# A change to a kernel

A Trainium2 kernel in raw Bass. Each change is traced through the code before it is run; then its result is given, and at the end why.

## The inputs

From the reference program:

~~~python
D_MODEL = 1024
BATCH = 1
SEQ = 512
DEPTH = 1
CHUNK = 64
D_MIX = D_MODEL
D_GMLP = D_MIX // 2
GMLP_GROUPS = 4
GMLP_GROUP_DIM = D_GMLP // GMLP_GROUPS
GMLP_BLOCK = 128
D_SB = D_MIX - D_GMLP
SB_HEADS = 8
SB_HEAD_DIM = D_SB // SB_HEADS
SB_QBLOCK = 128
N_EXPERTS = 64
TOP_K = 8
N_GROUPS = 8
TOPK_GROUPS = 4
D_EXPERT = D_MODEL // 4
D_SHARED = D_EXPERT
ROUTED_SCALE = 2.5
EPS = 1e-6
D_IN = 2 * D_GMLP + 3 * D_SB
kernel_name = 'hybrid_gmlp_stickbreak_moe_block'
_drawn_inputs = setup_inputs
def setup_inputs(seed: int = 0) -> dict:
    key = jax.random.key(seed)
    ks = jax.random.split(key, 24)
    n = lambda k, shape, s: jax.random.normal(k, shape, jnp.float32) * s
    L, D, E, F = DEPTH, D_MODEL, N_EXPERTS, D_EXPERT
    return {
        'x': n(ks[0], (BATCH, SEQ, D), 1.0),
        'c': n(ks[1], (BATCH, D), 1.0),
        'w_ada': n(ks[2], (L, D, 6 * D), 0.5 * D ** -0.5),
        'b_ada': n(ks[3], (L, 6 * D), 0.02),
        'g_pre_mix': 1.0 + n(ks[4], (L, D), 0.02),
        'w_in': n(ks[5], (L, D, D_IN), D ** -0.5),
        'ln_sgu_g': 1.0 + n(ks[6], (L, D_GMLP), 0.02),
        'ln_sgu_b': n(ks[7], (L, D_GMLP), 0.02),
        'w_spatial': n(ks[8], (L, GMLP_GROUPS, GMLP_BLOCK, GMLP_BLOCK), GMLP_BLOCK ** -0.5),
        'b_spatial': 1.0 + n(ks[9], (L, GMLP_GROUPS, GMLP_BLOCK), 0.1),
        'g_branch': 1.0 + n(ks[10], (L, D_MIX), 0.02),
        'w_out': n(ks[11], (L, D_MIX, D), D_MIX ** -0.5),
        'g_post_mix': 1.0 + n(ks[12], (L, D), 0.02),
        'g_pre_ffn': 1.0 + n(ks[13], (L, D), 0.02),
        'w_router': n(ks[14], (L, D, E), D ** -0.5),
        'router_bias': n(ks[15], (L, E), 0.01),
        'w_gate': n(ks[16], (L, E, D, F), D ** -0.5),
        'w_up': n(ks[17], (L, E, D, F), D ** -0.5),
        'w_down': n(ks[18], (L, E, F, D), F ** -0.5),
        'ws_gate': n(ks[19], (L, D, D_SHARED), D ** -0.5),
        'ws_up': n(ks[20], (L, D, D_SHARED), D ** -0.5),
        'ws_down': n(ks[21], (L, D_SHARED, D), D_SHARED ** -0.5),
        'g_post_ffn': 1.0 + n(ks[22], (L, D), 0.02),
    }
def setup_inputs(seed=0):
    import zlib
    import numpy as np
    out = dict(_drawn_inputs(seed))
    spreads = {}
    factors = {'g_pre_mix': 3.143,
     'ln_sgu_g': 6.824,
     'ln_sgu_b': 7.047,
     'g_branch': 4.027,
     'g_post_mix': 3.784,
     'g_post_ffn': 8.0}
    for name, (base, spread) in spreads.items():
        noise = np.random.default_rng([zlib.crc32(name.encode()), seed]).standard_normal(out[name].shape)
        drawn = base * np.exp(spread * noise) if base else spread * noise
        out[name] = __import__('jax').numpy.asarray(drawn.astype(out[name].dtype))
    for name, factor in factors.items():
        out[name] = (out[name] * factor).astype(out[name].dtype)
    return out
~~~

## The kernel

This version passes the check below. Parts that the changes do not touch are left out, as marked.

~~~python
from contextlib import ExitStack
import concourse.bass as bass
from concourse import mybir
F32 = mybir.dt.float32
F32R = mybir.dt.float32r
BF16 = mybir.dt.bfloat16
I32 = mybir.dt.int32
ALU = mybir.AluOpType
ACT = mybir.ActivationFunctionType
AX_X = mybir.AxisListType.X
P = 128
D = 1024
T = 512
TT = T // P
KD = D // P
KH = KD // 2
# ... lines 17 to 28 left out
F = 256
KF = F // P
# ... lines 31 to 38 left out
SLOTS = 2
HC = 1024
DC = 512
def block_kernel(nc, x, c, w_ada, b_ada, g_pre_mix, w_in, ln_sgu_g, ln_sgu_b, w_spatial, b_spatial,
                 g_branch, w_out, g_post_mix, g_pre_ffn, w_router, router_bias, w_gate, w_up,
                 w_down, ws_gate, ws_up, ws_down, g_post_ffn, out):
    with ExitStack() as ctx:
        def sem(name):
            return ctx.enter_context(nc.semaphore(name))
        base = 16512
        def at(name, shape, dt, off):
            return nc.alloc_sbuf_tensor_at(name, shape, dt, offset=base + off)
        KB = 1024
        raw = at("raw", [P, SLOTS, 2, 2048], F32, 0)
        rawd = at("rawd", [P, SLOTS, KF, D], F32, 32 * KB)
        wdlo = at("wdlo", [P, SLOTS, KF, D], F32R, 32 * KB)
        wdhi = [at("wdhi0", [P, KF, DC], F32R, 116 * KB), at("wdhi1", [P, KF, DC], F32R, 189 * KB + 512)]
        acth = at("acth", [P, KF, P], F32R, 185 * KB)
        actl = at("actl", [P, KF, P], F32R, 188 * KB + 512)
        whi = at("whi", [P, SLOTS, 2, 2048], F32R, 48 * KB)
        wlo = [at("wlo0", [P, 2, 2048], F32R, 96 * KB), at("wlo1", [P, 2, 2048], F32R, 80 * KB)]
# ... lines 60 to 68 left out
        wraw = at("wraw", [P, 2, KH, 512], F32, 48 * KB)
        wphi = at("wphi", [P, 2, KH, 512], F32R, 64 * KB)
        wplo = at("wplo", [P, 2, KH, 512], F32R, 80 * KB)
# ... lines 72 to 82 left out
        wsd = at("wsd", [P, KF, D], F32, 40 * KB)
# ... lines 84 to 125 left out
        wsp = at("wsp", [P, GROUPS, P], F32, small0 + 1280)
        sq = at("sq", [P, T], F32, small0 + 1280)
        wspt = at("wspt", [P, GROUPS, P], F32, small0 + 3328)
        ident = small("ident", [P, P], F32)
        identb = small("identb", [P, P], BF16)
        ones = small("ones", [P, P], F32)
        ustrb = small("ustrb", [P, P], BF16)
        onesb = small("onesb", [P, P], BF16)
        iotab = small("iotab", [P, P], BF16)
        s_onehot = at("s_onehot", [P, TT, P], BF16, 186 * KB)
        sg = small("sg", [P, F], F32)
        act_s = small("act_s", [P, KF, P], F32)
        actt = at("actt", [P, KF, P], F32, 184 * KB)
        sht = at("sht", [P, 2, KF, P], F32, 64 * KB)
        ysh = [at(f"ysh{t}", [P, D], F32, (140, 172, 136, 176)[t] * KB) for t in range(TT)]
        c_col = small("c_col", [P, KD], F32)
        sc_col = small("sc_col", [P, KD], F32)
        a1c = small("a1c", [P, KD], F32)
        b1c = small("b1c", [P, KD], F32)
        bsc = small("bsc", [P, KD], F32)
        bsh = small("bsh", [P, KD], F32)
        gpm = small("gpm", [P, KD], F32)
        gb = small("gb", [P, KD], F32)
        bsp = small("bsp", [P, GROUPS], F32)
        rb = small("rb", [P, E], F32)
        wr = at("wr", [P, KD, E], F32, 190 * KB)
        stat = small("stat", [P, 6, TT], F32)
# ... lines 153 to 249 left out
        wo_o = sem("wo_o")
        wo_x = sem("wo_x")
        h2_ok = sem("h2_ok")
        h2_out = [sem(f"h2_out{s}") for s in range(2)]
        h2_tr = sem("h2_tr")
        h2_ev = sem("h2_ev")
# ... lines 256 to 266 left out
        count_mm = sem("count_mm")
        ext_ok = sem("ext_ok")
        start_mm = sem("start_mm")
        selx_ok = sem("selx_ok")
        over_mm = sem("over_mm")
        over_ok = sem("over_ok")
        fill_step = sem("fill_step")
        fill_ok = sem("fill_ok")
        gu_in = [[sem(f"gu_in{s}_{half}") for half in range(2)] for s in range(SLOTS)]
# ... lines 276 to 282 stand in the diff
        gather_go = sem("gather_go")
        scatter_go = sem("scatter_go")
        gathered = [sem(f"gathered{s}") for s in range(SLOTS)]
        ht_tr = sem("ht_tr")
        hthi_ok = sem("hthi_ok")
        htlo_ok = sem("htlo_ok")
        gu_mm = sem("gu_mm")
        silu_ok = sem("silu_ok")
        act_ok = sem("act_ok")
# ... lines 292 to 314 left out
        wd_v = w_down.rearrange("e (p k) n -> e p (k n)", k=KF)
        y_v = y_rows.rearrange("(t p r) n -> t p r n", r=TOPK, p=P)
        SC1, SH1, GA1, SC2, SH2, GA2 = 1, 0, 2, 4, 3, 5
        FIRST = 8
        ADA_SLOT = [0, 1, 2, 3, 4, 5, 0, 1] + [n % 2 for n in range(FIRST, 24)]
        def ada_piece(n):
            return n // 4, n % 4
        def ada_count(n):
            return ADA_SLOT[:n + 1].count(ADA_SLOT[n])
        CHUNKS = [SH1, SC1, GA1, SC2, SH2, GA2]
# ... lines 325 to 332 stand in the diff
        OV = 2 * BANK
        ZOFF = {3: 0, 2: 512, 0: 896, 1: 1024}
        ZW = {t: P * (t + 1) for t in range(TT)}
        AOFF = {j: ZOFF[TT - 1 - j] for j in range(TT)}
        AW = {j: T - P * j for j in range(TT)}
        ST_X, ST_VS, ST_V, ST_G, ST_S, ST_O = range(6)
        def after(i, s, d):
            n = s + d
            return i + n // 2, n % 2
        def num(i, s):
            return i * 2 + s
# ... lines 344 to 351 left out
        def _(sp):
            sp.dma_start(c_col[:, :], c.rearrange("(p k) -> p k", k=KD)).then_inc(c_in, 16)
            for t in range(TT):
                sp.dma_start(xs[:, t, :], x[t * P:(t + 1) * P, :]).then_inc(x_in[t], 16)
            def load_win(i):
                g, h = i // 2, i % 2
                sp.dma_start(wraw[:, i % 2], win_v[:, KH * h:KH * (h + 1), COLG[g]:COLG[g] + 512])\
                  .then_inc(win_first[i], 16)
            for n in range(4 * len(CHUNKS)):
# ... lines 361 to 364 left out
                if ADA_SLOTS <= n < FIRST:
                    sp.wait_ge(sh_mm, n - ADA_SLOTS + 1)
                elif n >= FIRST:
                    sp.wait_ge(ada_used, n - 5)
                if n == 16:
                    sp.wait_ge(row_ok, 1)
                    sp.dma_start(grow[:, :], g_pre_ffn.partition_broadcast(P)).then_inc(grow_in, 16)
                if n == 21:
                    sp.wait_ge(row_ok, 2)
                    sp.dma_start(grow[:, :], g_post_ffn.partition_broadcast(P)).then_inc(grow_in, 16)
                sp.dma_start(ada[ADA_SLOT[n]][:, :, :], ada_v[:, 2 * q:2 * q + 2, CHUNKS[g] * D:(CHUNKS[g] + 1) * D])\
                  .then_inc(ada_in[ADA_SLOT[n]], 16)
            sp.wait_ge(proj_mm, 4 * PIECES)
            for n in range(2 * KD):
                if n >= WO_RING:
                    sp.wait_ge(wohi_ok, n - WO_RING + 1)
                    sp.wait_ge(wolo_ok, n - WO_RING + 1)
                sp.dma_start(woraw[:, n % WO_RING], wo_v[:, n // 2, (n % 2) * 512:(n % 2 + 1) * 512])\
                  .then_inc(wo_in[n % WO_RING], 16)
            def load_half(e, s, half):
                cols = slice(half * HC, (half + 1) * HC)
                for m_, w in enumerate((wg_v, wu_v)):
                    sp.dma_start(raw[:, s, m_, cols], w[bass.ds(e, 1)].rearrange("e p f -> p (e f)")[:, cols])\
                      .then_inc(gu_in[s][half], 16)
            def load_gate_up(e, s):
                for half in range(2):
                    load_half(e, s, half)
            def load_down(e, s):
                sp.dma_start(rawd[:, s].rearrange("p k n -> p (k n)"), wd_v[bass.ds(e, 1)].rearrange("e p f -> p (e f)"))\
                  .then_inc(wd_in[s], 16)
            for t in range(TT):
                if t == TT - 1:
                    sp.wait_ge(wo_mm, TT)
                    load_gate_up(0, 0)
                    load_gate_up(1, 1)
                sp.wait_ge(h2_ok, t + 1)
                sp.dma_start(h_rows[t * P:(t + 1) * P, :], h2p[:, t % 2].rearrange("p k q -> p (k q)"))\
# ... lines 402 to 411 stand in the diff
            load_down(1, 1)
            split_done(1)
            load_gate_up(3, 1)
# ... lines 415 to 421 stand in the diff
                    refill(i, s, num(i, s))
            sp.wait_ge(over_ok, 1)
            m = sp.value_load(npair[0:1, 0:1], min_val=0, max_val=OVER // 2)
            with sp.If(m > 0):
                with sp.Fori(E // 2, m + E // 2) as i:
                    for s in range(SLOTS):
                        e = sp.value_load(eid[0:1, bass.ds(num(i, s), 1)], min_val=0, max_val=E - 1)
                        refill(i, s, e)
            for s in range(SLOTS):
                sp.wait_ge(scattered[s], m * 16 + 16 * (E // 2))
            for t in range(TT):
                for g in range(2):
                    sp.dma_start(yall[:, t, 4 * g:4 * g + 4], y_v[t][:, 4 * g:4 * g + 4]).then_inc(y_in[2 * t + g], 16)
            for t in range(TT):
                for hf in range(2):
                    cols = slice(hf * 512, (hf + 1) * 512)
                    sp.wait_ge(out_ok, 2 * t + hf + 1)
                    sp.dma_start(out[t * P:(t + 1) * P, cols], xs[:, t, cols]).then_inc(out_done, 16)
            sp.wait_ge(out_done, 16 * 2 * TT)
        @block.gpsimd
        def _(gp):
# ... lines 443 to 469 left out
            for i in range(1, PIECES + 1):
                if 2 <= i < PIECES:
# ... lines 472 to 475 left out
                    gp.dma_start(wraw[:, i % 2], win_v[:, KH * h:KH * (h + 1), COLG[g]:COLG[g] + 512])\
                      .then_inc(win_in[i % 2], 16)
                if i >= 1:
                    j = i - 1
                    gp.wait_ge(wphi_ok, j + 1)
                    gp.tensor_tensor(wplo[:, j % 2, KH // 2:], wraw[:, j % 2, KH // 2:],
                                     wphi[:, j % 2, KH // 2:].bitcast(F32), ALU.subtract).then_inc(wplo_pool, 1)
# ... lines 483 to 488 left out
            for j in range(2 * KD):
                gp.wait_ge(wohi_ok, j + 1)
                cols = slice((j % 2) * 512, (j % 2 + 1) * 512)
                gp.tensor_tensor(wolo[:, j // 2, cols], woraw[:, j % WO_RING], wohi[:, j // 2, cols].bitcast(F32),
                                 ALU.subtract).then_inc(wolo_ok, 1)
# ... lines 494 to 499 left out
            gp.dma_start(wsd[:, :, :], ws_down.rearrange("(p k) n -> p k n", k=KF)).then_inc(wsd_in, 16)
# ... lines 501 to 508 left out
            def gather(i, s):
                gp.wait_ge(idx_ok, num(i, s) + 1)
                if not (isinstance(i, int) and i == 0):
                    gp.wait_ge(ht_tr, num(i, s) - 1)
# ... lines 513 to 516 left out
            def scatter(i, s):
                gp.wait_ge(y_ok, num(i, s) + 1)
                gp.wait_ge(idxs_ok, num(i, s) + 1)
                gp.sem_inc(scatter_go, 1)
                gp.indirect_dma_start(out=y_rows, out_offset=bass.IndirectOffsetOnAxis(ap=idxs[s][:, 0:1], axis=0),
                                      in_=ysb[s][:, :], in_offset=None,
                                      bounds_check=last_routed, oob_is_err=False).then_inc(scattered[s], 16)
            def step_pool(i, s, late=True):
                if late:
                    scatter(*after(i, s, -3))
                gather(*after(i, s, 2))
# ... lines 528 to 538 stand in the diff
            gather(0, 1)
            gather(1, 0)
            step_pool(0, 1, late=False)
            step_pool(1, 0, late=False)
            gp.wait_ge(over_ok, 1)
            n = gp.value_load(nover[0:1, 0:1], min_val=0, max_val=OVER)
            with gp.If(n > 0):
                with gp.Fori(0, n) as j:
                    e = gp.value_load(eid[0:1, bass.ds(j + E, 1)], min_val=0, max_val=E - 1)
                    gp.tensor_tensor(posb[:, :, bass.ds(j + E, 1)].rearrange("p t b -> p (t b)"),
# ... lines 549 to 568 left out
        def _(ac):
# ... lines 570 to 688 left out
                        A(wohi[:, n // 2, (n % 2) * 512:(n % 2 + 1) * 512], woraw[:, n % WO_RING], ACT.Copy)\
                            .then_inc(wohi_ok, 1)
                if h >= 3 and h % 2 == 1:
                    pair_out(ac, A, (h - 3) // 2)
            pair_out(ac, A, 3)
            take_root(ST_X)
            def shared_silu(t):
                ac.wait_ge(sgu_mm, t + 1)
                if t >= 1:
                    ac.wait_ge(sact_ok, t)
                A(sg[:, :], bank(SH_BANK[t])[:, 0:F], ACT.Silu).then_inc(ssg_ok, 1)
            def shared_evac(t):
                ac.wait_ge(sat_tr, t + 1)
                if t >= 2:
                    ac.wait_ge(sdn_mm, t - 1)
                A(sht[:, t % 2], bank(6)[:, 0:F].rearrange("p (k q) -> p k q", k=KF), ACT.Copy)\
                    .then_inc(sat_ev, 1)
            def shared_rows(t):
                ac.wait_ge(sdn_mm, t + 1)
                A(ysh[t][:, :], bank(4, 2), ACT.Copy).then_inc(sdn_ev, 1)
            def high(i, s, half):
                ac.wait_ge(gu_in[s][half], i * 32 + 32)
                if half == 0:
                    if not (isinstance(i, int) and i == 0):
                        ac.wait_ge(gu_mm, num(i, s) - 1)
                cols = slice(half * HC, (half + 1) * HC)
                A(whi[:, s, :, cols], raw[:, s, :, cols], ACT.Copy).then_inc(hi_ok, 1)
# ... lines 716 to 724 left out
            def squares_s(t):
                ac.wait_ge(wo_o, t + 1)
# ... lines 727 to 730 left out
            def rows_out(t):
                ac.wait_ge(h2_tr, t + 1)
                A(h2t[:, :, t * P:(t + 1) * P], bank(H2_BANK[t], 2).rearrange("p (k q) -> p k q", k=KD), ACT.Copy)\
                    .then_inc(h2_ev, 1)
            def silu(i, s):
                ac.wait_ge(gu_mm, num(i, s) + 1)
                A(sg[:, :], bank(GU_BANK[s])[:, 0:F], ACT.Silu).then_inc(silu_ok, 1)
            def ht_high(i, s):
                ac.wait_ge(ht_tr, num(i, s) + 1)
                A(hthi[s][:, :, :], bank(0, 2).rearrange("p (k q) -> p k q", k=KD), ACT.Copy).then_inc(hthi_ok, 1)
            def act_rows(i, s):
                ac.wait_ge(at_tr, num(i, s) + 1)
                A(actt[:, :, :], bank(3)[:, 0:F].rearrange("p (k q) -> p k q", k=KF), ACT.Copy).then_inc(actt_ok, 1)
                A(acth[:, :, :], bank(3)[:, 0:F].rearrange("p (k q) -> p k q", k=KF), ACT.Copy).then_inc(acth_ok, 1)
            def y_out(i, s):
                ac.wait_ge(dn_mm, num(i, s) + 1)
                if not (isinstance(i, int) and i == 0):
# ... lines 748 to 755 left out
            def step_act(i, s, late, e=None):
                if late >= 3:
                    y_out(*after(i, s, -3))
                    down_load(*after(i, s, -1), num(*after(i, s, -1)) if e is None else e)
                ht_high(i, s)
                if late >= 2:
                    down_high(*after(i, s, -2))
                high(i, s, 0)
                if late >= 2:
                    act_rows(*after(i, s, -2))
                high(i, s, 1)
                silu(*after(i, s, -1))
            for t in range(TT):
                branch_g(t)
                if t >= 2:
                    rows_out(t - 2)
                if t >= 1:
                    take_root(ST_O, t - 1, t)
                squares_s(t)
                take_root(ST_S, t, t + 1)
                if t == TT - 1:
                    rows_out(2)
# ... lines 778 to 802 stand in the diff
            with ac.Fori(3, E // 2) as i:
                for s in range(SLOTS):
                    step_act(i, s, 3)
            ac.wait_ge(over_ok, 1)
            m = ac.value_load(npair[0:1, 0:1], min_val=0, max_val=OVER // 2)
            with ac.If(m > 0):
                with ac.Fori(E // 2, m + E // 2) as i:
                    for s in range(SLOTS):
                        e = ac.value_load(eid[0:1, bass.ds(num(*after(i, s, -1)), 1)], min_val=0, max_val=E - 1)
                        step_act(i, s, 3, e)
# ... lines 813 to 818 left out
            silu(last, 1)
# ... lines 820 to 830 left out
        def _(pe):
# ... lines 832 to 861 left out
            cols = acc[:, 0, :].rearrange("p (q k) -> p k q", k=KD)
            for k in range(KD):
                ins = mm(ps[:, 7 * BANK + k:7 * BANK + k + 1], cols[:, k, :], ones[:, 0:1], start=True, stop=True)
# ... lines 865 to 877 left out
            def project(i):
# ... lines 879 to 881 left out
                if i < 2:
                    pe.wait_ge(h1_dve, KH * (i + 1))
                for m in range(4):
                    if h == 0 and g >= 1:
                        pe.wait_ge(proj_ev, 4 * (g - 1) + m + 1)
                    for k in range(KH):
                        wh, wl = wphi[:, i % 2, k, :], wplo[:, i % 2, k, :]
                        hh, hl = h1hi[:, KH * h + k, :], h1lo[:, KH * h + k, :]
                        for n, (w, x_) in enumerate(((wh, hh), (wl, hh), (wh, hl))):
# ... lines 891 to 894 left out
                            ins = mm(bank(m), st, mv, start=(h == 0 and k == 0 and n == 0),
                                     stop=(h == 1 and k == KH - 1 and n == 2))
# ... lines 897 to 991 left out
            def out_proj(t):
# ... lines 993 to 998 left out
                if t >= 2:
                    pe.wait_ge(wo_o, t - 1)
                for br in range(2):
                    if t == 3 and br == 1:
                        pe.wait_ge(h2_ev, 1)
                    for hf in range(2):
                        for k in range(4):
                            for n, (m_, w) in enumerate(((mixhi, wohi), (mixhi, wolo), (mixlo, wohi))):
                                ins = mm(bank(b0 + 2 * br + hf), m_[br][:, k, t * P:(t + 1) * P],
                                         w[:, 4 * br + k, hf * 512:(hf + 1) * 512],
                                         start=(k == 0 and n == 0), stop=(k == 3 and n == 2))
# ... lines 1010 to 1016 stand in the diff
                ins.then_inc(h2_tr, 1)
            def router(t):
                pe.wait_ge(h2_ev, t + 1)
                for k in range(KD):
                    ins = mm(ps[:, 2 * BANK + t * E:2 * BANK + (t + 1) * E], h2t[:, k, t * P:(t + 1) * P],
                             wr[:, k, :], start=(k == 0), stop=(k == KD - 1))
                if t == TT - 1:
                    ins.then_inc(lg_mm, 1)
            def shared_up(t):
                for k in range(KD):
                    ins = mm(bank(SH_BANK[t]), h2t[:, k, t * P:(t + 1) * P], wsgu[:, :, k, :],
                             start=(k == 0), stop=(k == KD - 1))
                ins.then_inc(sgu_mm, 1)
            def shared_tr(t):
                pe.wait_ge(sact_ok, t + 1)
                if t == 0:
                    pe.wait_ge(h2_ok, TT)
                else:
                    pe.wait_ge(sat_ev, t)
                for k in range(KF):
                    ins = transpose(bank(6)[:, k * P:(k + 1) * P], act_s[:, k, :])
                ins.then_inc(sat_tr, 1)
            def shared_down(t):
# ... lines 1040 to 1042 left out
                for hf in range(2):
                    for k in range(KF):
                        ins = mm(bank(4 + hf), sht[:, t % 2, k, :], wsd[:, k, hf * 512:(hf + 1) * 512],
                                 start=(k == 0), stop=(k == KF - 1))
# ... lines 1047 to 1058 left out
            def indices(i, s):
                pe.wait_ge(onehot_ok, num(i, s) + 1)
                for t in range(TT):
                    ins = mm(ps[:, 7 * BANK:7 * BANK + VC], s_onehot[:, t, :], vcur[:, t, :],
                             start=(t == 0), stop=(t == TT - 1))
                ins.then_inc(idx_mm, 1)
            def rows_in(i, s):
                pe.wait_ge(gathered[s], i * 16 + 16)
                if not (isinstance(i, int) and num(i, s) == 0):
                    pe.wait_ge(htlo_ok, num(i, s))
                for k in range(KD):
                    ins = transpose(ps[:, k * P:(k + 1) * P], hg[s][:, k, :])
                ins.then_inc(ht_tr, 1)
            def gate_up(i, s, k0, k1):
                if k0 == 0:
# ... lines 1074 to 1083 stand in the diff
                    mm(out_, hthi[s][:, k, :], lo, start=False, stop=False)
                    ins = mm(out_, htlo[s][:, k, :], hi, start=False, stop=(k == KD - 1))
                if k1 == KD:
                    ins.then_inc(gu_mm, 1)
            def acts_tr(i, s):
                pe.wait_ge(act_ok, num(i, s) + 1)
                for k in range(KF):
                    ins = transpose(ps[:, 3 * BANK + k * P:3 * BANK + (k + 1) * P], act_s[:, k, :])
                ins.then_inc(at_tr, 1)
            def down(i, s):
                pe.wait_ge(wd_in[s], i * 16 + 16)
                pe.wait_ge(actt_ok, num(i, s) + 1)
                if not (isinstance(i, int) and num(i, s) == 0):
                    pe.wait_ge(y_ok, num(i, s))
                for k in range(KF):
                    mm(bank(5), actt[:, k, :], rawd[:, s, k, DC:D], start=(k == 0), stop=(k == KF - 1))
                pe.wait_ge(wdlo_ok, num(i, s) + 1)
                pe.wait_ge(actl_ok, num(i, s) + 1)
                for k in range(KF):
                    for j, (a_, w) in enumerate(((acth, wdhi[s][:, k, :]), (acth, wdlo[:, s, k, 0:DC]),
                                                 (actl, wdhi[s][:, k, :]))):
                        ins = mm(bank(4), a_[:, k, :], w, start=(k == 0 and j == 0), stop=(k == KF - 1 and j == 2))
                ins.then_inc(dn_mm, 1)
            def block_pe(i, s):
                rows_in(*after(i, s, 1))
                indices(*after(i, s, 3))
                gate_up(i, s, 0, 3)
                acts_tr(*after(i, s, -1))
                gate_up(i, s, 3, KD)
                down(*after(i, s, -1))
            out_proj(0)
            out_proj(1)
            out_proj(2)
# ... lines 1117 to 1159 stand in the diff
                for s in range(SLOTS):
                    block_pe(i, s)
            m = pe.value_load(npair[0:1, 0:1], min_val=0, max_val=OVER // 2)
            with pe.If(m > 0):
                with pe.Fori(E // 2, m + E // 2) as i:
                    for s in range(SLOTS):
                        block_pe(i, s)
            acts_tr(m + (E // 2 - 1), 1)
            down(m + (E // 2 - 1), 1)
            def part_sum(t):
# ... lines 1170 to 1185 left out
        def _(v):
# ... lines 1187 to 1230 left out
            def low_out(br, k, src):
                return V.scalar_tensor_tensor(out=mixlo[br][:, k, :], in0=src,
                                              scalar=gb[:, 4 * br + k:4 * br + k + 1],
                                              in1=mixhi[br][:, k, :].bitcast(F32), op0=ALU.mult, op1=ALU.subtract)
# ... lines 1235 to 1250 left out
            def piece_low(i):
                v.wait_ge(wphi_ok, i + 1)
                V.tensor_tensor(wplo[:, i % 2, 0:KH // 2], wraw[:, i % 2, 0:KH // 2],
                                wphi[:, i % 2, 0:KH // 2].bitcast(F32), ALU.subtract).then_inc(wplo_dve, 1)
            for k in range(KD):
                v.wait_ge(h1_act, k + 1)
                then(V.tensor_copy(h1hi[:, k, :], h1f[:, k % 2]))
                V.tensor_tensor(h1lo[:, k, :], h1f[:, k % 2], h1hi[:, k, :].bitcast(F32), ALU.subtract)\
                    .then_inc(h1_dve, 1)
                if k == KH - 1:
# ... lines 1261 to 1342 left out
            def project_out(t):
                v.wait_ge(wo_a, t + 1)
                o = o_sb[:, t % 2, :]
                V.scalar_tensor_tensor(out=o, in0=bank((t % 2) * 4 + 2, 2), scalar=rs[:, ST_X, t:t + 1], in1=o,
                                       op0=ALU.mult, op1=ALU.add).then_inc(wo_o, 1)
# ... lines 1348 to 1353 left out
            def second_norm(t):
# ... lines 1355 to 1358 left out
                if t >= 2:
                    v.wait_ge(h2_out[t % 2], 16)
# ... lines 1361 to 1366 left out
                if t >= 1:
                    second_norm(t - 1)
                residual(t)
            second_norm(TT - 1)
            def shared_act(t):
                v.wait_ge(ssg_ok, t + 1)
                if t >= 1:
                    v.wait_ge(sat_tr, t)
                V.tensor_tensor(act_s[:, :, :].rearrange("p k q -> p q k"),
# ... lines 1376 to 1381 stand in the diff
            for t in range(TT):
                for g in range(EG):
                    ins = V.max(top2[:, t, g, :], biased[:, t, g * EPG:(g + 1) * EPG])
            then(ins)
            then(V.tensor_tensor(gs[:, :, :], top2[:, :, :, 0], top2[:, :, :, 1], ALU.add))
            mine = gs[:, :, :].unsqueeze(3).to_broadcast([P, TT, EG, EG])
            other = gs[:, :, :].unsqueeze(2).to_broadcast([P, TT, EG, EG])
            then(V.memset(gtri[:, :, :], 0.0))
            for g in range(1, EG):
                ins = V.memset(gtri[:, g, 0:g], 1.0)
            then(ins)
            then(V.tensor_tensor(gcmp[:, :, :, :], other, mine, ALU.is_gt))
            then(V.tensor_tensor(gcmp2[:, :, :, :], other, mine, ALU.is_equal))
            for t in range(TT):
                ins = V.tensor_tensor(gcmp2[:, t], gcmp2[:, t], gtri[:, :, :], ALU.mult)
            then(ins)
# ... lines 1398 to 1404 stand in the diff
            then(V.tensor_scalar(gm[:, :, :], gm[:, :, :], -NEG, NEG, ALU.mult, ALU.add))
            then(V.tensor_tensor(masked[:, :, :].rearrange("p t (g e) -> p t g e", g=EG),
                                 masked[:, :, :].rearrange("p t (g e) -> p t g e", g=EG), gmb, ALU.add))
            for t in range(TT):
                ins = V.max(top8[:, t, :], masked[:, t, :])
            then(ins)
            for t in range(TT):
                ins = V.match_replace(picked[:, t, :], top8[:, t, :], masked[:, t, :], 3.0e38)
# ... lines 1413 to 1418 stand in the diff
            for t in range(TT):
                ins = V.tensor_scalar(gates[:, t, 0:E], gates[:, t, 0:E], wsum[:, t:t + 1], SCALE_ROUTED,
                                      ALU.mult, ALU.mult)
            then(ins)
            for t in range(TT):
                ins = V.tensor_tensor_scan(rank[:, t, :], ones[:, 0:E], sel[:, t, :], 0.0, ALU.mult, ALU.add)
            then(ins)
            then(V.tensor_tensor(rank[:, :, :], rank[:, :, :], sel[:, :, :], ALU.subtract))
            v.wait_ge(const_ok, 2)
            V.tensor_scalar(vtab[:, :, 0:E, 2], rank[:, :, :], -1.0, None, ALU.mult)
            for part_ in range(3):
                then(V.tensor_copy(vtab[:, :, 0:E, 3 + part_], gates[:, :, :]))
                if part_ < 2:
                    then(V.tensor_tensor(gates[:, :, :], gates[:, :, :], vtab[:, :, 0:E, 3 + part_], ALU.subtract))
# ... lines 1433 to 1445 left out
            def over_select():
# ... lines 1447 to 1451 left out
                then(V.tensor_scalar(tmp32[:, :], iot32[:, :], ext[:, 1:2], None, ALU.subtract))
# ... lines 1453 to 1462 left out
            def col(tile, b):
                if isinstance(b, int):
                    return tile[:, b:b + 1]
                return tile[:, bass.ds(b, 1)]
            def onehot(i, s):
                b = num(i, s)
                src = vtab[:, :, b, :] if isinstance(b, int) else \
                    vtab[:, :, bass.ds(b, 1), :].rearrange("p t b v -> p t (b v)")
                V.tensor_copy(vcur[:, :, :], src)
                for t in range(TT):
                    pcol = posb[:, t, b:b + 1] if isinstance(b, int) else posb[:, t, bass.ds(b, 1)]
                    ins = V.tensor_scalar(s_onehot[:, t, :], iotab[:, :], pcol, None, ALU.is_equal)
                ins.then_inc(onehot_ok, 1)
            def tables(i, s):
                b = num(i, s)
                v.wait_ge(idx_mm, b + 1)
                if not (isinstance(i, int) and i == 0):
                    v.wait_ge(gathered[s], i * 16)
                both = slotv[:, :, b] if isinstance(b, int) else slotv[:, :, bass.ds(b, 1)].rearrange("p a b -> p (a b)")
                V.tensor_reduce(both, ps[:, 7 * BANK:7 * BANK + VC].rearrange("p (a c) -> p a c", a=2),
                                AX_X, ALU.add).then_inc(slotv_ok, 1)
                v.wait_ge(slotv_ok, b + 1)
                V.tensor_scalar(col(destr, b), both[:, 0:1], -1.0, float(NO_ROW), ALU.mult, ALU.add)\
                 .then_inc(destr_ok, 1)
                v.wait_ge(destr_ok, b + 1)
                V.tensor_scalar(idxg[s][:, :], col(destr, b), 3, None, ALU.logical_shift_right)\
                 .then_inc(idx_ok, 1)
            def low(i, s, half):
                v.wait_ge(hi_ok, num(i, s) * 2 + (half + 1))
                c0, c1 = half * HC, (half + 1) * HC
                V.tensor_tensor(wlo[s][:, :, c0:c1], raw[:, s, :, c0:c1], whi[:, s, :, c0:c1].bitcast(F32),
                                ALU.subtract).then_inc(lo_dve, 1)
            def times_up(i, s):
                v.wait_ge(silu_ok, num(i, s) + 1)
                gate_ = slotv[:, 1, num(i, s):num(i, s) + 1] if isinstance(i, int) else slotv[:, 1, bass.ds(num(i, s), 1)]
                V.scalar_tensor_tensor(out=act_s[:, :, :].rearrange("p k q -> p q k"),
                                       in0=sg[:, :].rearrange("p (q k) -> p q k", k=KF), scalar=gate_,
                                       in1=bank(GU_BANK[s])[:, F:2 * F].rearrange("p (q k) -> p q k", k=KF),
                                       op0=ALU.mult, op1=ALU.mult).then_inc(act_ok, 1)
            def ht_low(i, s):
                v.wait_ge(hthi_ok, num(i, s) + 1)
                V.tensor_tensor(htlo[s][:, :, :], bank(0, 2).rearrange("p (k q) -> p k q", k=KD),
                                hthi[s][:, :, :].bitcast(F32), ALU.subtract).then_inc(htlo_ok, 1)
            def rows_of(i, s):
                if not (isinstance(i, int) and i == 0):
                    v.wait_ge(scattered[s], i * 16)
                V.tensor_copy(idxs[s][:, :], col(destr, num(i, s))).then_inc(idxs_ok, 1)
            def down_low(i, s):
                v.wait_ge(wdhi_ok, num(i, s) + 1)
                V.tensor_tensor(wdlo[:, s, :, 0:DC], rawd[:, s, :, 0:DC], wdhi[s][:, :, :].bitcast(F32), ALU.subtract)\
                 .then_inc(wdlo_ok, 1)
            def act_low(i, s):
                v.wait_ge(acth_ok, num(i, s) + 1)
                V.tensor_tensor(actl[:, :, :], actt[:, :, :], acth[:, :, :].bitcast(F32), ALU.subtract)\
                 .then_inc(actl_ok, 1)
            def step_dve(i, s, late=3):
                if late >= 3:
                    rows_of(*after(i, s, -3))
                tables(*after(i, s, 2))
                ht_low(i, s)
                if late >= 2:
                    down_low(*after(i, s, -2))
                onehot(*after(i, s, 3))
                if late >= 2:
                    act_low(*after(i, s, -2))
                low(i, s, 0)
# ... lines 1529 to 1548 stand in the diff
            v.wait_ge(fill_ok, 1)
            with v.Fori(3, E // 2) as i:
                for s in range(SLOTS):
                    step_dve(i, s)
            m = v.value_load(npair[0:1, 0:1], min_val=0, max_val=OVER // 2)
            with v.If(m > 0):
                with v.Fori(E // 2, m + E // 2) as i:
                    for s in range(SLOTS):
                        step_dve(i, s)
            last = m + (E // 2 - 1)
# ... lines 1559 to 1561 left out
            times_up(last, 1)
# ... lines 1563 to 1576 left out
            def rows_done(t):
                factor(ST_S, D, t, t + 1)
                for hf in range(2):
                    cols = slice(hf * 512, (hf + 1) * 512)
                    V.scalar_tensor_tensor(out=xs[:, t, cols], in0=yall[:, t, 0, cols], scalar=rs[:, ST_S, t:t + 1],
                                           in1=xs[:, t, cols], op0=ALU.mult, op1=ALU.add).then_inc(out_ok, 1)
# ... lines 1583 to 1605 left out
~~~

## The check

Each version is built for the chip and then run in the instruction-level simulator with its race detector on. The run must end, and the outputs must be finite and agree with the reference within bounds. A version can fail by a data race, a semaphore race, a deadlock, NaN or inf, wrong values, a read of memory that it has not written, or a refusal by the build. The simulator fills memory that was never written with NaN and refuses most reads of bytes that still belong to an earlier tile.

## Change 1, to the kernel above

~~~diff
--- before.py
+++ after.py
@@ -276,7 +276,6 @@
         wd_in = [sem(f"wd_in{s}") for s in range(SLOTS)]
         hi_ok = sem("hi_ok")
         lo_dve = sem("lo_dve")
-        lo_pool = sem("lo_pool")
         onehot_ok = sem("onehot_ok")
         idx_mm = sem("idx_mm")
         idx_ok = sem("idx_ok")
@@ -325,8 +324,8 @@
         COLG = [DG, 0, 2 * DG, 2 * DG + 512, 2 * DG + 1024]
         PIECES = 2 * len(COLG)
         H1_BANK = [0, 1, 2, 3, 4, 5, 6, 4]
-        H2_BANK = [6, 2, 0, 4]
-        SH_BANK = [3, 1, 1, 3]
+        H2_BANK = [6, 2, 6, 4]
+        SH_BANK = [0, 1, 3, 3]
         GU_BANK = [6, 2]
         Y_BANK = [0, 2, 6, 0]
         Y_PE, Y_DVE = (0, 1, 2, 4), (5, 6, 7)
@@ -402,10 +401,7 @@
                   .then_inc(h2_out[t % 2], 16)
             load_down(0, 0)
             def split_done(b):
-                if isinstance(b, int) and b == 0:
-                    sp.wait_ge(lo_pool, 2)
-                else:
-                    sp.wait_ge(lo_dve, b * 2)
+                sp.wait_ge(lo_dve, b * 2 + 2)
             split_done(0)
             load_gate_up(2, 0)
             sp.wait_ge(sdn_mm, TT)
@@ -415,7 +411,7 @@
             def refill(i, s, e):
                 b = num(*after(i, s, -2))
                 for half in range(2):
-                    sp.wait_ge(lo_dve, b * 2 + (-1 + half))
+                    sp.wait_ge(lo_dve, b * 2 + (1 + half))
                     load_half(e, s, half)
             with sp.Fori(2, E // 2) as i:
                 for s in range(SLOTS):
@@ -528,11 +524,6 @@
             gp.wait_ge(wo_mm, TT)
             gp.memset(hg[0][:, :, :], 0.0)
             then(gp.memset(hg[1][:, :, :], 0.0))
-            for half in range(2):
-                gp.wait_ge(hi_ok, half + 1)
-                cols = slice(half * HC, (half + 1) * HC)
-                gp.tensor_tensor(wlo[0][:, :, cols], raw[:, 0, :, cols], whi[:, 0, :, cols].bitcast(F32),
-                                 ALU.subtract).then_inc(lo_pool, 1)
             gp.wait_ge(h2_out[0], 16 * TT // 2)
             gp.wait_ge(h2_out[1], 16 * TT // 2)
             gather(0, 0)
@@ -778,25 +769,28 @@
                 squares_o(t)
             take_root(ST_O, TT - 1, TT)
             shared_silu(0)
-            high(0, 0, 0)
+            shared_silu(1)
             rows_out(TT - 1)
             ac.wait_ge(lg_mm, 1)
             A(scores[:, :, :], ps[:, 2 * BANK:2 * BANK + TT * E].rearrange("p (t e) -> p t e", t=TT),
               ACT.Sigmoid).then_inc(sig_ok, 1)
             shared_evac(0)
-            shared_silu(1)
+            high(0, 0, 0)
             high(0, 0, 1)
+            shared_silu(2)
             shared_rows(0)
             shared_evac(1)
             shared_rows(1)
-            shared_silu(2)
-            shared_silu(3)
             shared_evac(2)
             shared_rows(2)
+            high(0, 1, 0)
+            high(0, 1, 1)
+            shared_silu(3)
+            ht_high(0, 0)
             shared_evac(3)
-            ht_high(0, 0)
             shared_rows(3)
-            step_act(0, 1, 1)
+            ht_high(0, 1)
+            silu(0, 0)
             step_act(1, 0, 2)
             for b in range(3, 6):
                 step_act(b // 2, b % 2, 3)
@@ -1010,7 +1004,7 @@
                 ins.then_inc(wo_mm, 1)
             def h2_transposes(t):
                 pe.wait_ge(h2_ok, t + 1)
-                pe.wait_ge(wo_o, (2, 3, 3, 4)[t])
+                pe.wait_ge(wo_o, (2, 3, 4, 4)[t])
                 for k in range(KD):
                     ins = transpose(ps[:, H2_BANK[t] * BANK + k * P:H2_BANK[t] * BANK + (k + 1) * P],
                                     h2p[:, t % 2, k, :])
@@ -1074,10 +1068,7 @@
                     pe.wait_ge(htlo_ok, num(i, s) + 1)
                 for k in range(k0, k1):
                     if k == 0 or k == KH:
-                        if isinstance(i, int) and num(i, s) == 0:
-                            pe.wait_ge(lo_pool, 1 + k // KH)
-                        else:
-                            pe.wait_ge(lo_dve, num(i, s) * 2 - 1 + k // KH)
+                        pe.wait_ge(lo_dve, num(i, s) * 2 + 1 + k // KH)
                     hi, lo = whi[:, s, :, k * F:(k + 1) * F], wlo[s][:, :, k * F:(k + 1) * F]
                     out_ = bank(GU_BANK[s])
                     mm(out_, hthi[s][:, k, :], hi, start=(k == 0), stop=False)
@@ -1117,43 +1108,43 @@
             h2_transposes(0)
             out_proj(3)
             h2_transposes(1)
-            h2_transposes(2)
-            pe.wait_ge(h2_ev, 2)
             pe.wait_ge(wsgu_in, 32)
             shared_up(0)
+            h2_transposes(2)
             pe.wait_ge(wr_in, 16)
+            pe.wait_ge(h2_ev, 2)
             router(0)
             router(1)
+            shared_up(1)
+            shared_tr(0)
             h2_transposes(3)
             router(2)
             router(3)
-            shared_tr(0)
-            shared_up(1)
+            shared_up(2)
             pe.wait_ge(wsd_in, 16)
             shared_down(0)
             shared_tr(1)
             positions()
             tokens()
             shared_down(1)
-            shared_up(2)
-            indices(0, 0)
-            shared_up(3)
-            indices(0, 1)
             shared_tr(2)
             shared_down(2)
+            indices(0, 0)
+            indices(0, 1)
+            shared_up(3)
             indices(1, 0)
+            rows_in(0, 0)
             shared_tr(3)
-            rows_in(0, 0)
             shared_down(3)
             pe.wait_ge(ext_ok, 1)
             mm(ps[0:E, OV + 1:OV + 2], ustrb[0:E, 0:E], extb[:, :], start=True, stop=True)
             mm(ps[0:1, OV + 2:OV + 3], extb[:, :], onesb[0:E, 0:1], start=True, stop=True).then_inc(start_mm, 1)
             rows_in(0, 1)
+            gate_up(0, 0, 0, KD)
             pe.wait_ge(selx_ok, 1)
             mm(ps[0:1, OV + 64:OV + 64 + OVER], iote[:, :], selx[:, :], start=True, stop=True)
             mm(ps[:, OV + 128:OV + 128 + OVER], ones[0:E, :], jm[:, :], start=True, stop=True).then_inc(over_mm, 1)
             indices(1, 1)
-            gate_up(0, 0, 0, KD)
             pe.wait_ge(over_ok, 1)
             block_pe(0, 1)
             with pe.Fori(1, E // 2) as i:
@@ -1376,6 +1367,7 @@
                                 bank(SH_BANK[t])[:, F:2 * F].rearrange("p (q k) -> p q k", k=KF),
                                 sg[:, :].rearrange("p (q k) -> p q k", k=KF), ALU.mult).then_inc(sact_ok, 1)
             shared_act(0)
+            shared_act(1)
             v.wait_ge(sig_ok, 1)
             then(V.tensor_tensor(biased[:, :, :], scores[:, :, :],
                                  rb[:, :].unsqueeze(1).to_broadcast([P, TT, E]), ALU.add))
@@ -1398,7 +1390,6 @@
             then(V.tensor_tensor(gcmp[:, :, :, :], gcmp[:, :, :, :], gcmp2[:, :, :, :], ALU.add))
             then(V.tensor_reduce(gm[:, :, :], gcmp[:, :, :, :], AX_X, ALU.add))
             then(V.tensor_scalar(gm[:, :, :], gm[:, :, :], float(TOPG), None, ALU.is_lt))
-            shared_act(1)
             gmb = gm[:, :, :].unsqueeze(3).to_broadcast([P, TT, EG, EPG])
             then(V.tensor_tensor(masked[:, :, :].rearrange("p t (g e) -> p t g e", g=EG),
                                  biased[:, :, :].rearrange("p t (g e) -> p t g e", g=EG), gmb, ALU.mult))
@@ -1413,6 +1404,7 @@
             then(ins)
             then(V.tensor_tensor(sel[:, :, :], picked[:, :, :], masked[:, :, :], ALU.not_equal))
             V.tensor_copy(selb[:, :, :], sel[:, :, :]).then_inc(sel_ok, 1)
+            shared_act(2)
             then(V.tensor_tensor(gates[:, :, 0:E], scores[:, :, :], sel[:, :, :], ALU.mult))
             then(V.tensor_reduce(wsum[:, :], gates[:, :, 0:E], AX_X, ALU.add))
             then(V.reciprocal(wsum[:, :], wsum[:, :]))
@@ -1529,20 +1521,26 @@
                 low(i, s, 1)
                 times_up(*after(i, s, -1))
             onehot(0, 0)
-            shared_act(2)
             tables(0, 0)
             onehot(0, 1)
-            shared_act(3)
             tables(0, 1)
             onehot(1, 0)
+            low(0, 0, 0)
+            low(0, 0, 1)
+            shared_act(3)
             over_count()
+            low(0, 1, 0)
             v.wait_ge(sat_tr, TT)
             ht_low(0, 0)
             over_select()
+            low(0, 1, 1)
             tables(1, 0)
             onehot(1, 1)
+            ht_low(0, 1)
             over_tables()
-            step_dve(0, 1, late=1)
+            tables(1, 1)
+            onehot(2, 0)
+            times_up(0, 0)
             step_dve(1, 0, late=2)
             for b in range(3, 6):
                 step_dve(b // 2, b % 2)
~~~

### Trace

1. The diff, in order.
   - The semaphore `lo_pool` is removed.
   - `H2_BANK` becomes [6,2,6,4] and `SH_BANK` becomes [0,1,3,3].
   - `split_done` and `refill` (SP) use new `lo_dve` thresholds.
   - GpSimd loses its split of block 0 (`raw`, `whi`, `wlo[0]`).
   - ACT start-up is reordered: `shared_silu(1)` comes early, and `high(0,1,0)` and `high(0,1,1)` move before `shared_silu(3)` and `shared_evac(3)`. `step_act(0,1,1)` is unrolled.
   - `h2_transposes(2)` waits `wo_o` 4 instead of 3.
   - `gate_up` waits `lo_dve` at `2b+1` and `2b+2`.
   - PE start-up is reordered.
   - DVE moves `shared_act(1)`, `(2)` and `(3)`, adds `low(0,0,*)`, and unrolls `step_dve(0,1)`.

2. Do the `lo_dve` counts agree? DVE issues `low(0,0,0)`, `low(0,0,1)`, `low(0,1,0)`, `low(0,1,1)`, giving 1, 2, 3, 4; `step_dve(1,0)` then gives 5 and 6.
   - `gate_up` for b=0 waits 1 and 2, for b=1 waits 3 and 4, and for b=2 waits 5 and 6.
   - `split_done(0)` waits 2 and `split_done(1)` waits 4.
   - `refill(2,0)` has b=2 and waits 5 and 6; the last block keeps the same formula.
   - `hi_ok` reaches 1 to 4 in the order (0,0,0), (0,0,1), (0,1,0), (0,1,1), which matches the waits in `low`.
   The counts are consistent.

3. `H2_BANK[2]`=6 takes banks 6 and 7. `out_proj(3)` writes banks 4 to 7 (b0=4). `project_out(3)` reads `bank(6, 2)` and increments `wo_o` to 4, and `h2_transposes(2)` now waits 4. `rows_out(0)` read bank 6 before `h2_ev` 1, on which `out_proj(3)` waits before br=1. Banks 6 and 7 are free for the transposes.

4. Does `shared_tr(0)` overwrite bank 6 before `rows_out(2)` has read it? It waits `sact_ok` 1, which needs `ssg_ok` 1 from `shared_silu(0)`. ACT issues that after `rows_out(2)`, and the Trainium skill's PSUM page calls the ScalarE queue strict FIFO. The chain closes it.

5. Shared banks.
   - `shared_up(0)` writes bank 0 after `h2_transposes(1)` waited `wo_o` 3. That follows `wo_a` 3, so `out_proj(2)` is consumed as far as the printed lines show.
   - `shared_up(1)` writes bank 1 on the same ground.
   - `shared_up(2)` writes bank 3 after the explicit `h2_ev` 2 wait, when `rows_out(1)` has read banks 2 and 3.
   - `shared_up(3)` reuses bank 3 after `shared_tr(2)` waited `sact_ok` 3, so `shared_act(2)` has read it.
   - The banks of `positions` and `tokens` are in left-out lines and stay open.

6. Is there a wait cycle?
   - ACT `shared_silu(1)` needs `sgu_mm` 2. PE reaches it after `h2_transposes(2)`, `router(0)` and `router(1)`, which need `h2_ev` 2, already given by ACT.
   - PE `shared_tr(0)` needs `h2_ok` 4, from `second_norm(3)`, whose ACT root precedes `shared_silu(0)`.
   - `rows_out(3)` needs `h2_tr` 4, whose transposes follow `shared_tr(0)`. DVE `shared_act(1)` needs `sat_tr` 1, which is also supplied.
   - `shared_silu(3)` needs `sgu_mm` 4. PE reaches `shared_up(3)` after `indices(0,1)`, needing `onehot_ok` 2, which DVE gives before `low(0,0,0)`.
   - DVE `shared_act(3)` needs `ssg_ok` 4 from `shared_silu(3)`, which ACT issues after `high(0,1,*)` on loaded weights.
   - `rows_in(0,1)` needs `htlo_ok` 1. DVE gives it after `sat_tr` 4, which PE has issued earlier.
   - `gate_up(0,0)` now precedes the `selx_ok` matmuls and needs `lo_dve` 2 and `htlo_ok` 1, both issued before `over_select`.
   No cycle appears in the printed lines.

7. What memory does the earlier `high(0,1,*)` write? `whi = at("whi", [P, SLOTS, 2, 2048], F32R, 48 * KB)` takes 2·2·2048·4 = 32 KB, from 48 to 80 KB. Slot 0 is 48 to 64 KB and slot 1 is 64 to 80 KB. Within slot 1, m=0 is 64 to 72 KB, and half 0 (columns 0 to 1023) is 64 to 68 KB.
   `sht = at("sht", [P, 2, KF, P], F32, 64 * KB)` takes 2·2·128·4 = 2 KB, from 64 to 66 KB: index 0 is 64 to 65 KB and index 1 is 65 to 66 KB. So `sht` lies inside `whi` slot 1, half 0.

8. Is the overlap in time closed? Formerly `high(0,1,0)` ran inside `step_act(0,1,1)`, after `shared_rows(3)` had waited `sdn_mm` 4, so every read of `sht` was over. Now ACT issues `shared_rows(2)`, then `high(0,1,0)`, `high(0,1,1)`, `shared_silu(3)`, `ht_high(0,0)` and `shared_evac(3)`. For t=0 to 2 it is closed: `shared_rows(2)` waits `sdn_mm` 3. For t=3, `A(sht[:, t % 2], ...)` writes 65 to 66 KB after `high(0,1,0)` put weights there. It replaces `whi[:, 1, 0, 256:512]`, the gate weights of block 1 for k=1.

9. Who reads these bytes meanwhile? DVE `low(0,1,0)` reads `whi[:, 1, :, 0:1024]` after `hi_ok` 3. Is that read ordered against the write of `shared_evac(3)`?
   - `shared_evac(3)` waits `sat_tr` 4 and `sdn_mm` 2.
   - `sat_tr` 4 comes from `shared_tr(3)`, which needs `sact_ok` 4 from `shared_act(3)`. DVE issues that before `low(0,1,0)`, separated by `over_count()`.
   - PE work in front of `shared_tr(3)` needs `onehot_ok` 3 and `gathered[0]` 16, both led to by DVE work that also precedes `low(0,1,0)`.
   - ACT `ht_high(0,0)` needs only `ht_tr` 1.
   - No wait on `lo_dve` 3 stands before the write. In the other direction, `low(0,1,0)` does not wait for `sat_ev` 4; DVE waits `sat_tr` 4 only after it.
   The read and the write are unordered in both directions.

10. The values suffer too. `gate_up(0,1)` later reads `whi[:, 1, ...]` for k=1 with activations in the gate half. Nothing rewrites that slot first, since `refill` into `raw` does not touch `whi` and the next `high` on slot 1 is for block 3. Expert 1's output would be wrong, at least in its low bits, on any schedule in which the run reaches its end.

11. Weighing. The count changes and the h2 banks hold, and no cycle was found. The fault is the alias of `sht` with `whi` slot 1. It gives an unordered ACT write against a DVE read during start-up, and wrong expert 1 values afterwards. With the race detector on, the missing order is met before any output comparison. The forecast is a data race, with wrong values as the runner-up.

Verdict before the run: it fails with a data race (chance of passing: 3 in 100).

### Result

The version read memory that it had not written, or went out of bounds.

~~~text
RuntimeError: Attempt to read data for sbuf tensor whi_56 (id: 13) accessed memory that's potentially conflicting with
  - sht_138 (line 50, 
~~~

## Trying a fix

Steps 7 to 9 found this fault: `whi_56` is the tensor read, `sht_138` the conflicting one. Line 50 is the shared allocator `at`; the rest is cut. Repair must put both slot 1 `high` calls after `shared_rows(3)`, whose `sdn_mm` 4 wait ends the last `sht` read, if `sht` and `whi` keep their bytes.

~~~diff
--- before.py
+++ after.py
@@ -784,10 +784,10 @@
             shared_evac(2)
             shared_rows(2)
-            high(0, 1, 0)
-            high(0, 1, 1)
             shared_silu(3)
             ht_high(0, 0)
             shared_evac(3)
             shared_rows(3)
+            high(0, 1, 0)
+            high(0, 1, 1)
             ht_high(0, 1)
             silu(0, 0)
~~~

Both `sht` writes and PE reads now end before `whi` slot 1 is written, and `hi_ok` keeps its order 1 to 4. DVE may wait longer in `low(0, 1, 0)`, but PE reaches `shared_down(3)` without needing `lo_dve` 3, so no printed cycle arises. The open risks are the left-out banks of `positions` and `tokens`, since `shared_up(2)` now fills bank 3 before them, and left-out tensors that may share bytes with `wlo[1]`, now written before `over_select`. Chance of passing: 77 in 100.

The patched version passed the check.

The patched version passes, so the patch cures the fault; it was not run on a chip. It gives up the early fill of `whi` slot 1 beside the last shared tile; the other reorders stay. "Repair must put both" is too strong as to the bytes: `high(0, 1, 1)` writes 68 to 72 and 76 to 80 KB, clear of `sht`. It moves along only to keep the `hi_ok` order. The risks forecast from left-out lines did not show.

## Why change 1 failed

The deciding rule is the check's own: most reads of bytes that another tile has taken are refused. The read in `gate_up(0, 1)` is certain to come after the overwrite, because `gate_up(0, 1)` waits `htlo_ok` 2, hence `ht_high(0, 1)`, which ACT issues after `shared_evac(3)`. `low(0, 1, 0)` may have met it first.

Before the change, `step_act(0, 1, 1)` came after `shared_rows(3)`, whose `sdn_mm` wait ended every use of `sht`. A chip would be harmed: the ScalarE queue is strict FIFO by the Trainium skill's PSUM page, so block 1 would multiply by shared-expert activations in place of the high part of its k=1 gate weights (not run).

The trace in hindsight. Step 11 went wrong: "With the race detector on, the missing order is met before any output comparison." It ranked the missing order of step 9 above the certain overwrite of step 10, and set that overwrite only against the output comparison. The check states that the simulator "refuses most reads of bytes that still belong to an earlier tile", and `whi` and `sht` are two names on the same bytes.

Step 10 had the facts: nothing rewrites the slot, and `gate_up(0, 1)` reads it. It labelled them wrong values "on any schedule in which the run reaches its end", without applying that rule.

The missing order of step 9, between `low(0, 1, 0)` and `shared_evac(3)`, was not reported as a race. In the patched version it is supplied: `low(0, 1, 0)` waits `hi_ok` 3, which ACT now gives after `shared_evac(3)`. The overwrite is gone too, since the bytes are still shared but the uses of `sht` end before `high(0, 1, 0)` fills them.

To carry over. When a reorder moves a buffer's fill ahead of the last write to an alias that shares any of its bytes, follow the bytes to the next read under the first name. If that read is certain to come after the alias write, forecast the checker's refusal of the read ahead of a value mismatch.
